# A change to a kernel

A Trainium2 kernel in Tile. Each change is traced through the code before it is run; then its result is given, and at the end why.

## The inputs

From the reference program:

~~~python
D_MODEL = 1024
BATCH = 1
SEQ = 256
DEPTH = 1
GRID_W = 64
CTX_LEN = 256
MLA_HEADS = 8
MLA_NOPE = 64
MLA_ROPE = 32
MLA_QK = MLA_NOPE + MLA_ROPE
MLA_V = 64
Q_LORA = 384
KV_LORA = 256
NA_HEADS = 8
NA_DIM = 64
NA_WIN_H = 8
NA_WIN_W = 16
MIX_WIDTH = MLA_HEADS * MLA_V + NA_HEADS * NA_DIM
Q_COLS = Q_LORA + NA_HEADS * NA_DIM
KV_COLS = KV_LORA + MLA_ROPE + 2 * NA_HEADS * NA_DIM
N_GROUPS = 4
EXPERTS_PER_GROUP = 4
N_EXPERTS = N_GROUPS * EXPERTS_PER_GROUP
TOP_K_IN_GROUP = 2
D_EXPERT = 512
Q_BLOCK = 128
ROPE_THETA = 10000.0
NORM_EPS = 1e-6
MASK_VALUE = -1e30
CHUNK = 64
D_MIX = D_MODEL
HEAD_DIM = 64
N_HEADS_A = 8
N_HEADS_B = 8
D_A = N_HEADS_A * HEAD_DIM
D_B = N_HEADS_B * HEAD_DIM
SG_BLOCK = 128
D_FF = 2816
CONV_W = 3
EPS = 1e-6
D_IN = 2 * D_A + 3 * D_B + N_HEADS_B
_drawn_inputs = setup_inputs
def setup_inputs(seed=0):
    out = dict(first_inputs(seed))
    for name, value in second_inputs(seed + 1).items():
        if name != "x":
            out[name + "_2"] = value
    return out
def setup_inputs(seed=0):
    import zlib
    import numpy as np
    out = dict(_drawn_inputs(seed))
    spreads = {}
    factors = {'b_mod': 2.728,
     'norm_attn_g': 8.0,
     'norm_ffn_g': 4.956,
     'q_a_norm_g': 8.0,
     'kv_a_norm_g': 8.0,
     'na_rel_bias': 4.467,
     'b_router_group': 8.0,
     'b_router_expert': 8.0,
     'norm_mix_g_2': 3.508,
     'sg_ln_g_2': 7.938,
     'norm_ffn_g_2': 11.191,
     'b_conv_2': 22.955,
     'norm_final_g_2': 21.554,
     'sg_b_2': 3.254}
    for name, (base, spread) in spreads.items():
        noise = np.random.default_rng([zlib.crc32(name.encode()), seed]).standard_normal(out[name].shape)
        drawn = base * np.exp(spread * noise) if base else spread * noise
        out[name] = __import__('jax').numpy.asarray(drawn.astype(out[name].dtype))
    for name, factor in factors.items():
        out[name] = (out[name] * factor).astype(out[name].dtype)
    return out
~~~

## The kernel

This version passes the check below. Parts that the changes do not touch are left out, as marked.

~~~python
import math
from contextlib import ExitStack
import numpy as np
import concourse.bass as bass
import concourse.tile as tile
from concourse import mybir
F32 = mybir.dt.float32
F32R = mybir.dt.float32r
I32 = mybir.dt.int32
AF = mybir.ActivationFunctionType
OP = mybir.AluOpType
AX = mybir.AxisListType
PSUM = bass.MemoryType.PSUM
P = 128
D = 1024
KD = 8
T = 256
EPS = 1e-6
NEG = -1e30
NE = 16
CAP = 64
# ... lines 22 to 26 left out
        self.at, self.parts, self.n = {}, [], 0
# ... lines 28 to 32 left out
        self.at[name] = (self.n, self.n + a.shape[1])
# ... lines 34 to 37 left out
def _consts():
    c, ca, cz = Cols(), Cols(), Cols()
    f = np.float32
    c.add("ident", np.eye(P, dtype=f))
# ... lines 42 to 62 left out
    c.add("slot", np.broadcast_to(np.arange(CAP, dtype=f) - f(1000.0), (P, CAP)))
# ... lines 64 to 83 left out
NA_MOD = [0, 2, 4, 6, 8, 10, 12, 14]
MOD_END = 3
MOD_END1 = 1
NA_FROM = 8
MLA_MOD = []
MLA_MOE = [1, 1, 1, 1, 1, 1, 1, 1, 0, 0, 0, 0, 1, 1]
ON_POOL = (5, 7)
PRE_AT = (0, 2)
# ... lines 92 to 97 stand in the diff
DELAY_FROM = NF - 2
LASTCUT = 94
KIND = [1] * 9 + [0, 0, 1, 0, 0, 2, 2, 2, 3, 3, 4, 1]
FIRST = "m0 m1 w0 w3"
WARM = 30
EARLY = ("x0 j4 g0 x1 r0 c0 s0 h0 pA g1 j1 c1 h1 pB A0 g2 A1 c2 h2 g3 B0 B1 c3 h3 A2 B2 pC g4 C0 C1 B3 c4 g5 h4 A3 C2 A4 c5 h5 B4 C3 g6 A5 c6 g7 h6 B5 C4 l0 A6 c7 h7 "
         "B6 C5 B7 A7 C6 C7")
MANUAL = {mybir.EngineType.PE}
# ... lines 106 to 108 left out
def layout(i):
# ... lines 110 to 158 left out
    we = np.empty((NE, 6, P, 2048), np.float32)
    we[:, 0:2] = g["w_gate"][0].reshape(NE, 2, 4, P, 512).transpose(0, 1, 3, 2, 4).reshape(NE, 2, P, 2048)
    we[:, 2:4] = g["w_up"][0].reshape(NE, 2, 4, P, 512).transpose(0, 1, 3, 2, 4).reshape(NE, 2, P, 2048)
    we[:, 4:6] = g["w_down"][0].reshape(NE, 2, 2, P, 1024).transpose(0, 1, 3, 2, 4).reshape(NE, 2, P, 2048)
    out["wE"] = we
# ... lines 164 to 179 left out
    out["gfin"] = np.ascontiguousarray(g["norm_final_g_2"].reshape(1, D))
    return out
def build(tc, xT, cT, consts, constsA, constsZ, vec, wmod, wA, relb, wE, wC, sgw, sgb, sgln, gfin, out, dbg=None):
# ... lines 183 to 185 left out
    mm = nc.tensor.matmul
# ... lines 187 to 190 left out
    with ExitStack() as top:
        def pool(st, name, bufs=1, side="left", **kw):
# ... lines 193 to 199 left out
        psp = top.enter_context(tc.tile_pool(name="psp", bufs=8, space=PSUM))
        top.enter_context(tc.manual_schedule(engines=MANUAL))
        X = cp.tile([P, KD, T], F32, name="X")
# ... lines 203 to 206 left out
        nc.sync.dma_start(X, xT)
        nc.gpsimd.dma_start(C[:, :ccut], consts[:, :ccut])
        ones = cp.tile([P, P], F32, name="ones")
        nc.vector.memset(ones, 1.0)
# ... lines 211 to 216 left out
        nc.scalar.activation(junk, eps, AF.Silu)
# ... lines 218 to 223 left out
        ident = cst("ident")
# ... lines 225 to 228 left out
        def bank():
            return psp.tile([P, 512], F32, name=nm_("b"), tag="b")
        order_only = mybir.DependencyInfo(mybir.DependencyClass.NoSync, mybir.DependencyReason.DATA)
        complete = mybir.DependencyInfo(mybir.DependencyClass.Sync, mybir.DependencyReason.DATA)
        last = [None]
        after = [None]
# ... lines 235 to 237 left out
        def queue(d):
            if last[0] is not None:
                tc.add_manual_dep(d.ins, last[0].ins.name, order_only, reason="loads in order")
            last[0] = d
# ... lines 242 to 244 left out
        def load(src, n=2048, pl=None, cuts=1):
            t = (pl or rawp).tile([P, 2048], F32, name=nm_("raw"), tag="raw")
# ... lines 247 to 253 left out
        def halves(raw, n=2048, slots=None, step=1024, on=None):
            out = []
            for a in range(0, n, step):
# ... lines 257 to 261 left out
                else:
                    hl = slots.tile([P, 2048], F32R, name=nm_("whl"), tag="raw")
                h, l = hl[:, :1024], hl[:, 1024:]
                hc = nc.scalar.copy(h[:, : b - a], raw[:, a:b])
                after[0] = (on or nc.vector).tensor_sub(l[:, : b - a], raw[:, a:b], h[:, : b - a])
                if lowdep:
                    follow(after[0], lowdep[1])
                    if a:
                        follow(hc, lowdep[0])
                if hold:
# ... lines 272 to 274 left out
                    follow(hc, g[0])
# ... lines 276 to 285 left out
        def moe_chunk(i):
            p, r = divmod(i, 12)
            return wE[2 * p + r % 2, r // 2]
# ... lines 289 to 294 left out
        def rstd_cols(sums, n, col):
            nb = sums.shape[-1] // P
            pc = bank()
            for b in range(nb):
                mm(pc[:, b:b + 1], sums[:, b * P:(b + 1) * P], ones[:, 0:1], start=True, stop=True)
            return nc.scalar.activation(col, pc[:, :nb], AF.Sqrt, bias=eps, scale=1.0 / n), nc.vector.reciprocal(col, col)
        def spread(col):
            nb = col.shape[-1]
            pb = bank()
            for b in range(nb):
                mm(pb[:, b * P:(b + 1) * P], col[:, b:b + 1].to_broadcast([P, P]), ident, start=True, stop=True)
            return pb
        sr = ExitStack()
        with ExitStack() as sa:
            ap = pool(sa, "ap")
            big = pool(sr, "big", bufs=BIG, side="right")
            def bigt(shape, name, dt=F32):
                n = int(np.prod(shape[1:]))
                t = big.tile([P, 2048], dt, name=name, tag="raw")
                t = t[:shape[0], :n]
                if len(shape) == 3:
                    return t.rearrange("p (a b) -> p a b", a=shape[1])
                if len(shape) == 4:
                    return t.rearrange("p (a b c) -> p a b c", a=shape[1], b=shape[2])
                return t
            mod2 = cp.tile([P, 32], F32, name="mod2")
# ... lines 321 to 328 left out
            def mod_mm(i, raw):
                hf, k = divmod(i, KD)
                if k == 0:
                    pmod[hf] = bank()
                for j in range(4):
                    mm(pmod[hf][32 * j:32 * j + 32], sil[:, k], raw[:, j * 512:(j + 1) * 512], start=k == 0, stop=k == KD - 1)
# ... lines 335 to 338 left out
            def mod_end(hf):
                while due and due[0][0] < KD * (hf + 1):
                    mod_mm(*due.pop(0))
                rows = ar.tile([P, 512], F32, name=f"rm{hf}", tag="rm", bufs=1)
                nc.vector.tensor_copy(rows, pmod[hf])
                return lambda: mod_cols(hf, rows)
            def mod_cols(hf, rows):
                pt = bank()
                for i in range(4):
                    nc.tensor.transpose(pt[:, i * P:(i + 1) * P], rows[:, i * P:(i + 1) * P], ident)
                src = pt.rearrange("p (i j w) -> p j i w", i=4, w=32)[:, :, :, 0]
                o = hf * 16
                nc.vector.tensor_add(mod2[:, o:o + 16].rearrange("p (j i) -> p j i", i=4), src,
                                     vv("b_mod")[:, 16 + o:32 + o].rearrange("p (j i) -> p j i", i=4))
            oH, oL = pairhl("o")
            with ExitStack() as sp:
                pp = pool(sp, "pp")
                pr = pool(sp, "pr", bufs=2)
                CX = bigt([P, KD, T], "CX")
# ... lines 358 to 364 left out
                silu = nc.scalar.activation(sil[:, :, 0:2], vv("cond").rearrange("p (k r) -> p k r", r=2), AF.Silu)
                pj = bank()
                for k in range(WARM):
                    mm(pj[:, :P], ones, ones, start=True, stop=True)
                sqs_, d = [], silu
                for i, src in enumerate((X, CX)):
                    sq = bigt([P, KD, T], f"sq{i}")
# ... lines 372 to 384 left out
                def sums(i):
                    for b in range(2):
                        for k in range(1 + i):
                            mm(pcol[:, 2 * i + b:2 * i + b + 1], sqs_[i][:, k, b * P:(b + 1) * P], ones[:, 0:1],
                               start=i + b == 0, stop=i + b + k == 3)
                def busy(n):
                    for _ in range(n):
                        mm(pj[:, :T], ones, X[:, 0], start=True, stop=True)
                r1 = pp.tile([P, 768], F32, name="r1", tag="rows3")[:, :512]
                rs_ = [r1]
                def spread_r1(_):
                    rs_[0] = spread(col)
                def rest(_):
# ... lines 398 to 400 left out
                def rstd_first(_):
                    nc.scalar.activation(col, pcol[:, 0:4], AF.Sqrt, bias=eps, scale=1.0 / D)
                    nc.vector.reciprocal(col, col)
                hHt = [bigt([P, 4, 512], f"hH{i}", F32R) for i in range(2)]
                hLt = [bigt([P, 4, 512], f"hL{i}", F32R) for i in range(2)]
# ... lines 406 to 412 left out
                def gemv(c):
                    raw = mraw[c] if c in mraw else load(wmod[c])
                    pms[c] = bank()
                    for k in range(KD):
                        j = 32 * (k % 4)
                        mm(pms[c][j:j + 32, 0:256], sil[:, k], raw[:, k * 256:(k + 1) * 256], start=k < 4, stop=k >= 4)
                def cols(c):
# ... lines 420 to 427 left out
                    nc.vector.tensor_scalar(G[:, c, 2:4], pc[:, 2:4], bs[:, c:c + 1], gA[:, c:c + 1], op0=OP.add, op1=OP.mult)
                def operand(c):
                    d = pr.tile([P, 512], F32, name=f"d{c}", tag="d", bufs=2)
                    r = rs_[0] if c < 2 else r1
                    nc.vector.tensor_mul(d[:, :T], X[:, c], r[:, :T])
                    nc.vector.tensor_mul(d[:, T:], CX[:, c], r[:, T:])
                    acts.append(nc.scalar.activation(d[:, :T], d[:, :T], AF.Identity, scale=G[:, c, 2:3], bias=G[:, c, 0:1]))
                    nc.vector.tensor_scalar(d[:, T:], d[:, T:], G[:, c, 3:4], G[:, c, 1:2], op0=OP.mult, op1=OP.add)
# ... lines 436 to 439 left out
                def ready_w(group):
                    c = {"A": 0, "B": 3, "C": 4}[group]
                    raw = wraw[c] if c in wraw else load(wA[c])
                    lowdep[:] = ops[len(ops) - 1]
                    early[group] = [(hl, bank()) for hl in halves(raw, slots=None if c == 0 else big)]
# ... lines 445 to 498 left out
                for c, g in enumerate("BC"):
                    for j, (hl, ps) in enumerate(early[g]):
                        for hh in range(2):
                            h = 2 * (2 * c + j) + hh
                            own, other = slice(64 * hh, 64 * hh + 64), slice(64 - 64 * hh, 128 - 64 * hh)
# ... lines 504 to 525 left out
                for i, bt in enumerate((bigt([P, 2048], "bias"), bigt([P, 1024], "biasL"))):
                    n = (32, 16)[i]
                    bw = bt.rearrange("p (r c) -> p r c", c=64)
                    for r in range(2):
                        src = bass.AP(relb.tensor, offset=(4 * i + 1 - r) * 8 * BW + 63, ap=[[56 * BW - 1, 64], [BW, n], [1, 64]])
                        d = nc.gpsimd.dma_start(bw[64 * r:64 * r + 64], src)
                        tc.add_manual_dep(d.ins, ops[KD - 1][0].ins.name, complete, reason="behind the first weights")
                    nc.vector.tensor_add(bw, bw, cstA("win").unsqueeze(1).to_broadcast([P, n, 64]))
                    bias.append(bt.rearrange("p (r h c) -> p r h c", h=8, c=64))
                pv = [bank() for _ in range(4)]
                for c in range(4):
# ... lines 537 to 542 left out
                    for kk in range(2):
                        k = 2 * c + kk
                        s = slice(kk * 512, (kk + 1) * 512)
                        for b in range(4):
                            tb = slice(b * P, (b + 1) * P)
# ... lines 548 to 550 left out
                for c in range(2):
                    for j, hl in enumerate(split(wA[5 + c])):
                        ps = proj(hl, 0, T)
                        for hh in range(2):
                            rw = slice(64 * hh, 64 * hh + 64)
                            other = slice(64 - 64 * hh, 128 - 64 * hh)
                            h = 2 * (2 * c + j) + hh
                            for to in (rw, other):
                                nc.scalar.activation(NQH[to, h], ps[rw, :T], AF.Copy, scale=0.125)
                                nc.vector.scalar_tensor_tensor(NQL[to, h], ps[rw, :T], 0.125, NQH[rw, h], op0=OP.mult, op1=OP.subtract)
# ... lines 561 to 564 left out
            KM = [bigt([96, 4, 512], f"KM{i}") for i in range(2)]
            VM = bigt([P, 4, 512], "VM")
            QM = bigt([96, 8, T], "QM")
            for km in KM:
                nc.vector.tensor_copy(km[64:96], kr[0:32].unsqueeze(1).to_broadcast([32, 4, 512]))
            lexp = [None]
            def softmax(ps, n):
                nm = ar.tile([P, 1], F32, name=nm_("nm"), tag="nm", bufs=3)
                nc.vector.tensor_reduce(nm, ps, axis=AX.X, op=OP.max, negate=True)
                rs = ar.tile([P, 1], F32, name=nm_("rs"), tag="rs", bufs=3)
                pt = ar.tile([P, 512], F32, name=nm_("P"), tag="P", bufs=LEAD + 1)
                lexp[0] = nc.scalar.activation(pt[:, :n], ps, AF.Exp, bias=nm, accum_out=rs)
                nc.vector.reciprocal(rs, rs)
                after[0] = nc.vector.tensor_scalar(pt[:, :n], pt[:, :n], rs, None, op0=OP.mult)
                return pt
            class Unit:
                def __init__(self, pair, na, b, hh, group):
                    self.pair, self.na, self.b, self.hh, self.group = pair, na, b, hh, group
                def scores(self):
                    pair, b, hh = self.pair, self.b, self.hh
                    h = 2 * pair + hh
                    tb = slice(b * P, (b + 1) * P)
# ... lines 587 to 600 left out
                def turn(self):
                    pt = bank()
                    for kb in range(4):
                        nc.tensor.transpose(pt[:, kb * P:(kb + 1) * P], self.p[:, kb * P:(kb + 1) * P], ident)
                    self.pS = ar.tile([P, 512], F32, name=nm_("pS"), tag="pS", bufs=4)
                    nc.scalar.copy(self.pS, pt)
            def values(ua, ub):
                pair, b, na = ua.pair, ua.b, ua.na
                tb = slice(b * P, (b + 1) * P)
# ... lines 610 to 648 left out
            def ukv_v(b):
                ps = bank()
                tb = slice(b * P, (b + 1) * P)
# ... lines 652 to 656 left out
            def uq(g):
                ws_ = halves(load(wA[10 + g], 1152), 1152, step=768)
                for b in range(2):
                    pqs[b, g] = bank()
                    tb = slice(b * P, (b + 1) * P)
# ... lines 662 to 667 left out
            def uq_rope(b, g):
                cb = cs[:, b:b + 1].to_broadcast([P, 4, 16])
                sb_ = sn[:, b:b + 1].to_broadcast([P, 4, 16])
# ... lines 671 to 682 left out
            def uq_turn(b, g):
                pt = bank()
                for j in range(4):
                    nc.tensor.transpose(pt[:96, j * P:(j + 1) * P], qts[b, g][:, j], ident)
# ... lines 687 to 715 left out
            bigB = [None]
# ... lines 717 to 719 left out
            def moe_next():
# ... lines 721 to 726 left out
                pl, tag = {1: (big, "raw"), 2: (bigB[-1], "raw"), 3: (wp, "w"), 4: (ho, "tL")}[kind]
                t = pl.tile([P, 2048], F32, name=nm_("raw"), tag=tag)
# ... lines 729 to 735 left out
            def w_out_tile(c0, ks, m, then=None):
                if m % 4 == 0 and c0 + m // 4 not in ws:
                    ws[c0 + m // 4] = halves(w_raw[c0 + m // 4])
                h, l = ws[c0 + m // 4][(m % 4) // 2]
                ps = bank()
                for i, k in enumerate(ks):
                    s = slice((m % 2) * 512 + i * P, (m % 2) * 512 + (i + 1) * P)
                    mm3(ps[:, :T], (h[:, s], l[:, s]), (oH[:, k], oL[:, k]), i == 0, i == 3)
                nc.vector.scalar_tensor_tensor(X[:, m], ps[:, :T], mod2[:, m:m + 1], X[:, m], op0=OP.mult, op1=OP.add)
            def mla_every(i):
                if i in MLA_MOD:
                    mod_step(NA_FROM + len(NA_MOD) + MLA_MOD.index(i))
                for _ in range(MLA_MOE[i] if i < len(MLA_MOE) else 0):
# ... lines 749 to 758 left out
        bigB.append(pool(sb, "bigB", bufs=3))
        mix = bigt([P, 2048], "mix")
# ... lines 761 to 764 left out
        nc.vector.scalar_tensor_tensor(G2, mod2[:, 16:24], 1.0, vv("norm_ffn_g"), op0=OP.add, op1=OP.mult)
        ws[14], ws[15] = halves(w_raw[14]), halves(w_raw[15], slots=bigB[-1])
        wr = vv("w_router").rearrange("p (k n) -> p k n", n=20)
        wrG = sgt[:, 0:160].rearrange("p (k n) -> p k n", n=20)
        nc.vector.tensor_mul(wrG, wr, G2.unsqueeze(2).to_broadcast([P, KD, 20]))
        wrS = sgt[:, 160:320].rearrange("p (k n) -> p k n", n=20)
        nc.vector.tensor_mul(wrS, wr, mod2[:, 8:16].unsqueeze(2).to_broadcast([P, KD, 20]))
        lg0 = bp.tile([P, 20], F32, name="lg0")
        nc.vector.tensor_reduce(lg0, wrS.rearrange("p k n -> p n k"), axis=AX.X, op=OP.add)
        lgs = [bank(), bank()]
        tks = {}
        acc2 = mix[:, 0:T]
        sqs = [mix[:, T:2 * T], mix[:, 2 * T:3 * T]]
        def tile_end(m):
            for b in range(2):
                xb = X[:, m, b * P:(b + 1) * P]
                mm(lgs[b][:, 0:20], xb, wrG[:, m], start=m == 0, stop=m == KD - 1)
        for m in range(8):
# ... lines 783 to 785 left out
            if m == 0:
                nc.scalar.activation(acc2, X[:, m], AF.Square)
            else:
                sq = sqs[m % 2]
                nc.scalar.activation(sq, X[:, m], AF.Square)
                if m < 7:
                    nc.gpsimd.tensor_add(acc2, acc2, sq)
        tile_end(KD - 1)
        for b in range(2):
            mm(lgs[b][:, 32:33], acc2[:, b * P:(b + 1) * P], ones[:, 0:1], start=True, stop=False)
            mm(lgs[b][:, 32:33], sq[:, b * P:(b + 1) * P], ones[:, 0:1], start=False, stop=True)
        pl0 = bank()
        mm(pl0[:, 0:20], ones, lg0, start=True, stop=True)
        nc.vector.tensor_add(lg0, pl0[:, 0:20], vv("b_router"))
        for g in range(2):
            for b in range(2):
                tks[g, b] = bank()
                for k in range(4):
                    nc.tensor.transpose(tks[g, b][:, k * P:(k + 1) * P], X[:, 4 * g + k, b * P:(b + 1) * P], ident)
        ready.extend(moe_next() for _ in range(len(KIND) - moe_q[0]))
        dump("x1", X)
        with sb:
            def small(shape, name, dt=F32):
                return bp.tile([P] + shape, dt, name=name)
            def bc(ap_, n):
                return ap_.unsqueeze(len(ap_.shape)).to_broadcast(list(ap_.shape) + [n])
            col = small([2], "colB")
            for b in range(2):
                sq_ = nc.scalar.activation(col[:, b:b + 1], lgs[b][:, 32:33], AF.Sqrt, bias=eps, scale=1.0 / D)
# ... lines 815 to 817 left out
            for b in range(2):
                nc.vector.scalar_tensor_tensor(L[:, b].rearrange("p g j -> p (g j)"), lgs[b][:, 0:20], col[:, b:b + 1], lg0, op0=OP.mult, op1=OP.add)
# ... lines 820 to 823 left out
            nc.vector.tensor_reduce(mx_, L, axis=AX.X, op=OP.max)
            nc.vector.tensor_sub(L, L, bc(mx_, 4))
            lexp[0] = nc.scalar.activation(ex, L, AF.Exp)
            hT = ho.tile([P, 2, D], F32, name="hT", tag="tH")
            for g in range(2):
                for b in range(2):
                    follow(nc.scalar.activation(hT[:, b, g * 512:(g + 1) * 512], tks[g, b], AF.Copy, scale=col[:, b:b + 1]), lexp[0])
            e1 = small([2, 5, 4], "e1")
            nc.vector.scalar_tensor_tensor(e1, L, 0.0, prio, op0=OP.is_ge, op1=OP.mult)
            nc.vector.tensor_reduce(mx_, e1, axis=AX.X, op=OP.max)
# ... lines 834 to 836 left out
            nc.vector.scalar_tensor_tensor(d2, oh, NEG, L, op0=OP.mult, op1=OP.add)
            mx2 = small([2, 5], "mx2")
            nc.vector.tensor_reduce(mx2, d2, axis=AX.X, op=OP.max)
            nc.vector.tensor_tensor(e1, d2, bc(mx2, 4), op=OP.is_equal)
            nc.vector.tensor_mul(e1, e1, prio)
            nc.vector.tensor_reduce(mx2, e1, axis=AX.X, op=OP.max)
            nc.vector.tensor_tensor(e1, e1, bc(mx2, 4), op=OP.is_equal)
            nc.vector.tensor_add(e1, e1, oh)
            goh = oh[:, :, 0, :]
            top, exe = e1[:, :, 1:5], ex[:, :, 1:5]
            sel = small([2, 4, 4], "sel")
            nc.vector.tensor_mul(sel, top, bc(goh, 4))
# ... lines 849 to 854 stand in the diff
            nc.vector.scalar_tensor_tensor(place, sel, -1000.0, rk[:, 0:32].rearrange("p (b n) -> p b n", b=2), op0=OP.mult, op1=OP.add)
            slot = cst("slot")
            SS = {}
            def slots_of(p):
                SS[p] = mix[:, 1536 + p % 2 * 256:1792 + p % 2 * 256].rearrange("p (b e s) -> p b e s", b=2, e=2)
                for b in range(2):
                    nc.vector.tensor_tensor(SS[p][:, b], bc(place[:, b, 2 * p:2 * p + 2], CAP),
                                            slot.unsqueeze(1).to_broadcast([P, 2, CAP]), op=OP.is_equal)
                SS[p] = SS[p].rearrange("p b e s -> p b (e s)")
# ... lines 864 to 867 left out
            nc.vector.tensor_reduce(den[:, :, 1:5], comb, axis=AX.X, op=OP.add)
            nc.vector.tensor_reduce(den[:, :, 0:1], ex[:, :, 0:1], axis=AX.X, op=OP.add)
# ... lines 870 to 872 left out
            nc.vector.tensor_mul(cw, cw, den[:, :, 0:1].to_broadcast([P, 2, 4]))
            nc.vector.tensor_mul(comb, comb, bc(cw, 4))
            comb = comb.rearrange("p b g j -> p b (g j)")
            def late_routing():
                rk2 = bank()
                mm(rk2[:, 0:16], ones, sel[:, 0], start=True, stop=False)
                mm(rk2[:, 0:16], ones, sel[:, 1], start=False, stop=True)
                most = small([1], "most")
                nc.vector.tensor_reduce(most, rk2[:, 0:16], axis=AX.X, op=OP.max)
                nc.vector.tensor_copy(mosti, most)
                over = d2.rearrange("p b g j -> p (b g j)")[:, :32].rearrange("p (b n) -> p b n", b=2)
                nc.vector.scalar_tensor_tensor(over, place, float(CAP) - 1000.0, comb, op0=OP.is_ge, op1=OP.mult)
                ovT = sgt[:16, :T]
                ot = bank()
                for b in range(2):
                    nc.tensor.transpose(ot[:16, b * P:(b + 1) * P], over[:, b], ident)
                nc.vector.tensor_copy(ovT, ot[:16, :T])
                nc.gpsimd.dma_start(ovD, ovT)
                dump("comb", comb)
            mosti = small([1], "mosti", I32)
            ovD = tc.dram_tile([16, T], F32, name="ovD")
            pend = None
            def combine(yH, yL, ST, then=None):
                for m in range(KD):
# ... lines 897 to 901 left out
                    if m % 2 == 1:
                        for mi in (m - 1, m):
                            e = nc.vector.scalar_tensor_tensor(X[:, mi], ps[:, (mi % 2) * T:(mi % 2 + 1) * T], mod2[:, 24 + mi:25 + mi], X[:, mi],
                                                               op0=OP.mult, op1=OP.add)
# ... lines 906 to 909 left out
            def freed(*ends):
                used.extend(ends)
                for _ in ends:
                    if moe_q[0] < 12 * 8:
                        ready.append(moe_next())
            YY = bigt([P, 2, D], "YY", F32R)
            yH, yL = YY[:, 0], YY[:, 1]
            def affine(dst, src, k, on_vector):
                if on_vector:
                    nc.vector.tensor_scalar(dst, src, G2[:, k:k + 1], mod2[:, 8 + k:9 + k], op0=OP.mult, op1=OP.add)
                else:
                    nc.scalar.activation(dst, src, AF.Identity, scale=G2[:, k:k + 1], bias=mod2[:, 8 + k:9 + k])
            def gather(p):
                for g in range(2):
                    ps = bank()
                    for k in range(4):
                        for b in range(2):
                            d = (4 * g + k) * P
# ... lines 928 to 937 stand in the diff
                            s = slice(kk * 512, (kk + 1) * 512)
                            la = mm(ps[0:64], XE[:, k, 0:64], wa[:, s], start=k == 0, stop=k == KD - 1)
                            lb = mm(ps[64:128], XE[:, k, 64:128], wb[:, s], start=k == 0, stop=k == KD - 1)
                        freed(la, lb)
# ... lines 942 to 948 stand in the diff
                for b in range(2):
                    mm(aux[:, 256:272], SS[p][:, b], comb[:, b], start=b == 0, stop=b == 1)
                ST = br.tile([P, T], F32R, name=f"ST{p}", tag="ST")
                nc.vector.tensor_copy(ST, aux[:, :T])
                wt = br.tile([P, 1], F32, name=f"wt{p}", tag="wt")
                nc.vector.tensor_copy(wt[0:64], aux[0:64, 256 + 2 * p:257 + 2 * p])
                nc.vector.tensor_copy(wt[64:128], aux[64:128, 257 + 2 * p:258 + 2 * p])
# ... lines 956 to 962 stand in the diff
                nc.scalar.activation(sg, pg, AF.Silu)
                hd = sgt.rearrange("p (f t) -> p f t", f=4)
                for hf in range(2):
                    o = slice(hf * 256, hf * 256 + 256)
                    nc.vector.scalar_tensor_tensor(sg[:, o], sg[:, o], wt, pu[:, o], op0=OP.mult, op1=OP.mult)
                for hf in range(2):
                    o = slice(hf * 256, hf * 256 + 256)
                    pt = bank()[:, :256]
                    for i in range(2):
                        nc.tensor.transpose(pt[:, i * P:(i + 1) * P], hd[:, 2 * hf + i], ident)
# ... lines 973 to 977 left out
                for hf in range(2):
                    wa, wb = next_pair()
                    for ff in range(2):
                        f = 2 * hf + ff
                        for n in range(2):
                            s = slice(ff * D + n * 512, ff * D + (n + 1) * 512)
                            la = mm(pd[n][0:64], hd[:, f, 0:64], wa[:, s], start=f == 0, stop=f == 3)
                            lb = mm(pd[n][64:128], hd[:, f, 64:128], wb[:, s], start=f == 0, stop=f == 3)
                    freed(la, lb)
                for n in range(2):
                    o = slice(n * 512, (n + 1) * 512)
                    ylast = (nc.scalar.copy(yH[:, o], pd[n]), nc.vector.tensor_sub(yL[:, o], pd[n], yH[:, o]))
# ... lines 990 to 1035 stand in the diff
            hlast = list(ylast)
            def pre_high(i):
                hl = wp.tile([P, 2048], F32R, name=nm_("w"), tag="w")
                pre.append((hl[:, :1024], hl[:, 1024:]))
                return nc.scalar.copy(pre[i][0], raw0[:, i * 1024:(i + 1) * 1024])
            def pre_low(i, on):
                return on.tensor_sub(pre[i][1], raw0[:, i * 1024:(i + 1) * 1024], pre[i][0])
            def operands(k, e):
                if k in PRE_AT:
                    follow(pre_high(PRE_AT.index(k)), hlast[0])
                follow(e, hlast[1])
                hlast[0] = nc.scalar.activation(hH[:, k], X[:, k], AF.Copy, scale=gFM[:, k:k + 1])
# ... lines 1048 to 1057 left out
            for k in range(KD):
                if k in ON_POOL:
                    xg = sqs[ON_POOL.index(k) % 2]
                    nc.gpsimd.tensor_mul(xg, X[:, k], gFM[:, k:k + 1].to_broadcast([P, T]))
                    nc.gpsimd.tensor_sub(hL[:, k], xg, hH[:, k])
                else:
                    d = nc.vector.scalar_tensor_tensor(hL[:, k], X[:, k], gFM[:, k:k + 1], hH[:, k], op0=OP.mult, op1=OP.subtract)
# ... lines 1065 to 1068 left out
        dump("x2", X)
        sr.close()
        with ExitStack() as sc:
# ... lines 1072 to 1077 left out
            cr = pool(mst, "cr1", bufs=2)
# ... lines 1079 to 1085 left out
            def proj2_pair(wa, wb, lag):
                ps = [bank(), bank()]
                for _, i, k in sorted([(k, 0, k) for k in range(KD)] + [(k + lag, 1, k) for k in range(KD)]):
                    h, l = (wa, wb)[i]
                    s = slice(k * P, (k + 1) * P)
# ... lines 1091 to 1098 left out
            def proj2(hl):
                ps = bank()
                h, l = hl
                for k in range(KD):
                    s = slice(k * P, (k + 1) * P)
                    mm3(ps[:, :T], (h[:, s], l[:, s]), (hH[:, k], hL[:, k]), k == 0, k == KD - 1)
                return ps
            def tokproj(c0, meanwhile={}):
                pw = [bank(), bank()]
                for c in range(2):
                    ch = csplit(c0 + c)
                    for kk in range(4):
                        k = 4 * c + kk
                        h, l = ch[kk // 2]
                        s = slice((kk % 2) * 512, (kk % 2 + 1) * 512)
                        for b in range(2):
                            tb = slice(b * P, (b + 1) * P)
# ... lines 1116 to 1120 left out
            nc.gpsimd.dma_start(lnr, sgln[0:1].to_broadcast([P, 512]))
            sbr = mx.tile([P, 4, P], F32, name="sbr")
            sbv = sgb.rearrange("(j two) t -> two j t", two=2)
            for r in range(2):
                nc.gpsimd.dma_start(sbr[64 * r:64 * r + 64], sbv[r:r + 1].to_broadcast([64, 4, P]))
# ... lines 1126 to 1140 left out
            acc2 = mx.tile([P, 2, T], F32, name="acc2z")
            def squares(k):
                sq = acc2 if k == 0 else dec.rearrange("p a b -> p (a b)")[:, (k % 6) * 512:(k % 6 + 1) * 512].rearrange("p (a b) -> p a b", a=2)
                nc.scalar.activation(sq[:, 0], X[:, k], AF.Square)
                nc.scalar.activation(sq[:, 1], X[:, k], AF.Square, scale=gF[:, k:k + 1])
                if k:
                    nc.vector.tensor_add(acc2, acc2, sq)
# ... lines 1148 to 1154 left out
            for k in range(KD):
                s = slice(k * 8, (k + 1) * 8)
# ... lines 1157 to 1161 left out
            def norms():
                pc = bank()
                for i in range(2):
                    for b in range(2):
                        mm(pc[:, 2 * i + b:2 * i + b + 1], acc2[:, i, b * P:(b + 1) * P], ones[:, 0:1], start=True, stop=True)
                nc.vector.tensor_scalar(r1c, pc[:, 0:2], 1.0 / D, EPS, op0=OP.mult, op1=OP.add)
                nc.vector.tensor_scalar(rzc, pc[:, 2:4], 1.0 / D, None, op0=OP.mult)
                nc.vector.scalar_tensor_tensor(rzc, r1c, EPS, rzc, op0=OP.mult, op1=OP.add)
                nc.scalar.activation(rc, rc, AF.Sqrt)
                nc.vector.reciprocal(rc, rc)
            def norms_spread():
# ... lines 1173 to 1175 left out
                for j in range(4):
                    nc.vector.scalar_tensor_tensor(q[:, j], pqs[j][:, :T], 0.125, rz, op0=OP.mult, op1=OP.mult)
# ... lines 1178 to 1182 left out
            nc.vector.scalar_tensor_tensor(ab, fl, -1.0, fl, op0=OP.mult, op1=OP.max)
            nc.scalar.activation(ab, ab, AF.Exp, scale=-1.0)
            nc.scalar.activation(ab, ab, AF.Ln, bias=ones[0:8, 0:1])
# ... lines 1186 to 1196 left out
            def decay_turn():
                pt = bank()
                for b in range(2):
                    nc.tensor.transpose(pt[:, b * 8:(b + 1) * 8], ls[:, b * P:(b + 1) * P], ident[:8, :8])
# ... lines 1201 to 1213 left out
            def decay(h):
                pb = bank()
                for i in range(2):
                    mm(pb[:, i * T:(i + 1) * T], pick[:, h + i:h + i + 1].to_broadcast([40, P]), cs, start=True, stop=True)
# ... lines 1218 to 1222 left out
                nc.gpsimd.tensor_add(dv, dv, causal.unsqueeze(1).unsqueeze(1).to_broadcast([P, 2, 2, P]))
# ... lines 1224 to 1229 left out
            def gate_tok(pw):
# ... lines 1231 to 1234 left out
                nc.vector.tensor_reduce(st, va, axis=AX.X, op=OP.add)
                nc.vector.tensor_scalar(st, st, -1.0 / 64, None, op0=OP.mult)
# ... lines 1237 to 1240 left out
                nc.vector.tensor_reduce(sv, vs, axis=AX.X, op=OP.add)
# ... lines 1242 to 1244 left out
                nc.gpsimd.tensor_mul(va.rearrange("p (b g) d -> p b (g d)", b=2), va.rearrange("p (b g) d -> p b (g d)", b=2),
                                     lnr.unsqueeze(1).to_broadcast([P, 2, 512]))
# ... lines 1247 to 1257 left out
            def scores(j):
                rs = cr.tile([P, 2, 2], F32, name=nm_("rs"), tag="rs", bufs=4)
                nm = cr.tile([P, 2, 2], F32, name=nm_("nm"), tag="nm", bufs=4)
                pr = prs[j] = cr.tile([P, 2, 384], F32, name=nm_("sc"), tag="sc", bufs=4)
                pss_ = [bank(), bank()]
                for b in range(2):
                    for hh in range(2):
                        rw = slice(64 * hh, 64 * hh + 64)
# ... lines 1266 to 1268 left out
                for b in range(2):
                    v = pr[:, :, b * P:b * P + (b + 1) * P]
                    nc.vector.tensor_reduce(nm[:, b], v, axis=AX.X, op=OP.max, negate=True)
# ... lines 1272 to 1275 left out
            def turn_p(j):
                pts[j] = []
                for hh in range(2):
                    pT = bank()
                    for i in range(3):
                        nc.tensor.transpose(pT[:, i * P:(i + 1) * P], prs[j][:, hh, i * P:(i + 1) * P], ident)
                    pS = cr.tile([P, 384], F32, name=nm_("pSc"), tag="pS", bufs=4)
                    lastp[0] = nc.scalar.copy(pS, pT[:, :384])
                    pts[j].append(pS)
            def values_p(j):
                po = bank()
                for i in range(3):
                    for hh in range(2):
                        h = 2 * j + hh
                        rw = slice(64 * hh, 64 * hh + 64)
# ... lines 1291 to 1301 left out
            def gating(j):
# ... lines 1303 to 1307 left out
                ga = cr.tile([P, T], F32, name=f"ga{j}", tag="ga")
                nc.vector.tensor_add(ga.rearrange("p (b t) -> p b t", b=2), ps[:, :T].rearrange("p (b t) -> p b t", b=2),
                                     sbr[:, j:j + 1].to_broadcast([P, 2, P]))
# ... lines 1311 to 1325 left out
            pss = [bank() for _ in range(4)]
            def w_out_part(i, part):
                h, l = wt[i]
                for k in range(4 * part, 4 * part + 4):
                    s = slice(k * P, (k + 1) * P)
# ... lines 1331 to 1336 left out
            for k in range(KD):
                nc.vector.scalar_tensor_tensor(X[:, k], X[:, k], gF[:, k:k + 1], r1, op0=OP.mult, op1=OP.mult)
            dump("y1", X)
# ... lines 1340 to 1342 left out
            for c in range(0, 4, 2):
                if c:
                    wt = csplit(10 + c) + csplit(11 + c)
                    pss = [bank() for _ in range(4)]
                for i in range(4):
# ... lines 1348 to 1351 left out
                    nc.vector.tensor_add(X[:, m], X[:, m], pss[i][:, :T])
                    flast = (nc.scalar.activation(fH[:, m], X[:, m], AF.Copy, scale=gN[:, m:m + 1]),
                             nc.vector.scalar_tensor_tensor(fL[:, m], X[:, m], gN[:, m:m + 1], fH[:, m], op0=OP.mult, op1=OP.subtract))
                    slast = square_sum(sums, m, X[:, m], cr, "sqs")
                    if m == 4:
                        hold[:] = [flast]
            dump("x3", X)
            colD = cp.tile([P, 2], F32, name="colD")
            yo = [[bank(), bank()] for _ in range(2)]
            for k in range(KD):
                for b in range(2):
                    mm(yo[b][k // 4][:, (k % 4) * P:(k % 4 + 1) * P], X[:, k, b * P:(b + 1) * P], ident, start=k % 4 == 0, stop=False)
            pc = bank()
            for b in range(2):
                mm(pc[:, b:b + 1], sums[:, b * P:(b + 1) * P], ones[:, 0:1], start=True, stop=True)
            sq_ = nc.scalar.activation(colD, pc[:, 0:2], AF.Sqrt, bias=eps, scale=1.0 / D)
            nc.vector.reciprocal(colD, colD)
            warm(AF.Silu, sq_)
            mst.close()
            cc = pool(sc, "c2")
            cr = pool(sc, "cr2", bufs=2)
# ... lines 1373 to 1376 left out
            gfr = cc.tile([P, D], F32, name="gfr")
            nc.gpsimd.dma_start(gfr, gfin[0:1].to_broadcast([P, D]))
# ... lines 1379 to 1404 left out
            wd = [None]
# ... lines 1406 to 1461 left out
~~~

## The check

Each version is built for the chip and then run in the instruction-level simulator with its race detector on. The run must end, and the outputs must be finite and agree with the reference within bounds. A version can fail by a data race, a semaphore race, a deadlock, NaN or inf, wrong values, a read of memory that it has not written, or a refusal by the build. The simulator fills memory that was never written with NaN and refuses most reads of bytes that still belong to an earlier tile. Tile gives a tile its slot at its first write; tiles of one tag take their slots in the order in which the code first writes them, while other ready work may be reordered; a deadlock over slots is found when the kernel is built. The race detector takes semaphore waits and drains, with what follows from them, as order. Queue order serves between TensorE's matmuls and transposes, except in the row-tile case below; on another engine it does not order a compute instruction's write after an earlier compute instruction's read, whatever the distance. It also counts as data races, when nothing orders them, two engines on one PSUM bank and 32-partition quadrant, reads included; two matmuls from different row tiles of one tiling mode into one bank and quadrant; and two Pool instructions in which different Q7 cores both read or both write the same 16 partitions, the cores being counted from each operand's start partition. A wait on an engine's compute instruction covers its earlier compute instructions. Most reads of SBUF or PSUM bytes last written under another tensor's name are refused, padding included.

## Change 1, to the kernel above

~~~diff
--- before.py
+++ after.py
@@ -92,6 +92,7 @@
 PRE_LAG = 2
 DECAY_AT = ['', '', 't', 'c', '', 'd0', 'd4', '']
 WARM_Z = 8
+WARM_R = 4
 NORM_AT = (0, 2)
 ATTEND = ['d2 s0 g1 g0 s1', 'd6 g2 g3', 's2', 's3', '', '', '', '']
 LAG = 2
@@ -849,6 +850,8 @@
             self_ = sel.rearrange("p b g j -> p (b g j)")
             sel = sel.rearrange("p b g j -> p b (g j)")
             rk = bank()
+            for k in range(WARM_R):
+                mm(rk[:, 0:T], ones, acc2, start=True, stop=True)
             mm(rk[:, 0:32], cst("before"), self_, start=True, stop=False)
             mm(rk[:, 16:32], ones, sel[:, 0], start=False, stop=True)
             place = small([2, 16], "place")
@@ -928,10 +931,52 @@
                             mm(ps[:, k * P:(k + 1) * P], hT[:, b, d:d + P], SS[p][:, b], start=b == 0, stop=b == 1)
                     for k in range(4):
                         affine(XE[:, 4 * g + k], ps[:, k * P:(k + 1) * P], 4 * g + k, k % 2)
+            def overflow():
+                last[0] = None
+                with tc.If(n_most > CAP):
+                    spare = [bigB[-1].tile([P, 2048], F32, name=f"spare{c}", tag="raw") for c in range(3)]
+                    H2f, fw = spare[0].rearrange("p (k t) -> p k t", k=KD), spare[1:]
+                    for k in range(KD):
+                        ps = bank()
+                        for b in range(2):
+                            nc.tensor.transpose(ps[:, b * P:(b + 1) * P], hT[:, b, k * P:(k + 1) * P], ident)
+                        affine(H2f[:, k], ps[:, :T], k, False)
+                    hc = bigt([P, 5, T], "hc")
+                    hid, cr = hc[:, 0:4], hc[:, 4]
+                    with tc.For_i(0, NE, 1) as e:
+                        nc.gpsimd.dma_start(cr, ovD[bass.ds(e, 1)].to_broadcast([P, T]))
+                        def dload(c):
+                            t = fw[c % 2]
+                            nc.sync.dma_start(t, wE[bass.ds(e, 1), c].rearrange("o p n -> p (o n)"))
+                            return t
+                        wg = [dload(0), dload(1)]
+                        for f in range(4):
+                            pg = bank()
+                            for k in range(KD):
+                                s = slice((k % 4) * 512 + f * P, (k % 4) * 512 + (f + 1) * P)
+                                mm(pg[:, :T], wg[k // 4][:, s], H2f[:, k], start=k == 0, stop=k == KD - 1)
+                            nc.scalar.activation(hid[:, f], pg[:, :T], AF.Silu)
+                        wu = [dload(2), dload(3)]
+                        for f in range(4):
+                            pu = bank()
+                            for k in range(KD):
+                                s = slice((k % 4) * 512 + f * P, (k % 4) * 512 + (f + 1) * P)
+                                mm(pu[:, :T], wu[k // 4][:, s], H2f[:, k], start=k == 0, stop=k == KD - 1)
+                            nc.vector.tensor_mul(hid[:, f], hid[:, f], pu[:, :T])
+                            nc.vector.tensor_mul(hid[:, f], hid[:, f], cr)
+                        wd = [dload(4), dload(5)]
+                        for m in range(KD):
+                            ps = bank()
+                            for f in range(4):
+                                s = slice((f % 2) * D + m * P, (f % 2) * D + (m + 1) * P)
+                                mm(ps[:, :T], wd[f // 2][:, s], hid[:, f], start=f == 0, stop=f == 3)
+                            nc.vector.scalar_tensor_tensor(X[:, m], ps[:, :T], mod2[:, 24 + m:25 + m], X[:, m], op0=OP.mult, op1=OP.add)
             gather(0)
             for p in range(8):
-                def pairmm(ps, c0):
+                def pairmm(ps, between=None):
                     for hf in range(2):
+                        if hf and between:
+                            between()
                         wa, wb = next_pair()
                         for kk in range(4):
                             k = 4 * hf + kk
@@ -942,7 +987,7 @@
                 if p == 1:
                     late_routing()
                 pg = bank()
-                pairmm(pg, 0)
+                pairmm(pg, overflow if p == 7 else None)
                 aux = bank()
                 for b in range(2):
                     nc.tensor.transpose(aux[:, b * P:(b + 1) * P], SS[p][:, b], ident)
@@ -956,7 +1001,7 @@
                 pu = bank()
                 if p == 7:
                     combine(*pend)
-                pairmm(pu, 2)
+                pairmm(pu)
                 if 0 < p < 7:
                     combine(*pend)
                 sg = sgt
@@ -990,46 +1035,6 @@
                 pend = (yH, yL, ST)
                 if p == 2:
                     n_most = nc.values_load(mosti[0:1, 0:1], min_val=0, max_val=T)
-                if p == 6:
-                    last[0] = None
-                    with tc.If(n_most > CAP):
-                        spare = [bigB[-1].tile([P, 2048], F32, name=f"spare{c}", tag="raw") for c in range(3)]
-                        H2f, fw = spare[0].rearrange("p (k t) -> p k t", k=KD), spare[1:]
-                        for k in range(KD):
-                            ps = bank()
-                            for b in range(2):
-                                nc.tensor.transpose(ps[:, b * P:(b + 1) * P], hT[:, b, k * P:(k + 1) * P], ident)
-                            affine(H2f[:, k], ps[:, :T], k, False)
-                        hc = bigt([P, 5, T], "hc")
-                        hid, cr = hc[:, 0:4], hc[:, 4]
-                        with tc.For_i(0, NE, 1) as e:
-                            nc.gpsimd.dma_start(cr, ovD[bass.ds(e, 1)].to_broadcast([P, T]))
-                            def dload(c):
-                                t = fw[c % 2]
-                                nc.sync.dma_start(t, wE[bass.ds(e, 1), c].rearrange("o p n -> p (o n)"))
-                                return t
-                            wg = [dload(0), dload(1)]
-                            for f in range(4):
-                                pg = bank()
-                                for k in range(KD):
-                                    s = slice((k % 4) * 512 + f * P, (k % 4) * 512 + (f + 1) * P)
-                                    mm(pg[:, :T], wg[k // 4][:, s], H2f[:, k], start=k == 0, stop=k == KD - 1)
-                                nc.scalar.activation(hid[:, f], pg[:, :T], AF.Silu)
-                            wu = [dload(2), dload(3)]
-                            for f in range(4):
-                                pu = bank()
-                                for k in range(KD):
-                                    s = slice((k % 4) * 512 + f * P, (k % 4) * 512 + (f + 1) * P)
-                                    mm(pu[:, :T], wu[k // 4][:, s], H2f[:, k], start=k == 0, stop=k == KD - 1)
-                                nc.vector.tensor_mul(hid[:, f], hid[:, f], pu[:, :T])
-                                nc.vector.tensor_mul(hid[:, f], hid[:, f], cr)
-                            wd = [dload(4), dload(5)]
-                            for m in range(KD):
-                                ps = bank()
-                                for f in range(4):
-                                    s = slice((f % 2) * D + m * P, (f % 2) * D + (m + 1) * P)
-                                    mm(ps[:, :T], wd[f // 2][:, s], hid[:, f], start=f == 0, stop=f == 3)
-                                nc.vector.scalar_tensor_tensor(X[:, m], ps[:, :T], mod2[:, 24 + m:25 + m], X[:, m], op0=OP.mult, op1=OP.add)
             hH, hL = pairhl("z")
             pre = []
             raw0 = load(wC[0], cuts=2)
~~~

### Trace

1. The hunks, in order.
- Hunk 1 adds the constant `WARM_R = 4`.
- Hunk 2 adds four matmuls `mm(rk[:, 0:T], ones, acc2, start=True, stop=True)` into the bank `rk` (tag "b"), reading `ones` and `acc2 = mix[:, 0:T]`, ahead of the two rank matmuls.
- Hunk 3 wraps the `tc.If(n_most > CAP)` block in `overflow()`, and gives `pairmm` a callback `between`, called before the `hf == 1` half. It touches `bigB[-1]` and `big` (tag "raw"), tag "b", `X`, `hT`, `ovD`, `last`.
- Hunk 4 calls `overflow` in the middle of the gate matmuls into `pg` at p = 7.
- Hunk 5 drops the argument 2 from the `pu` call.
- Hunk 6 removes the block from the end of trip p = 6.

2. The warm matmuls as operands. `ones` is [128, 128] F32 in SBUF, `acc2` is [128, 256] F32 in SBUF, the output is 256 fp32 columns, 1 KiB of a 2 KiB bank. Who writes `acc2`? `nc.scalar.activation(acc2, X[:, m], AF.Square)` at m = 0 fills all 256 columns under the name `mix`, and GpSimd adds m = 1..6. `slots_of` writes `mix[:, 1536:1792]` and `mix[:, 1792:2048]`, `sqs` covers 256:768, so columns 0:256 keep the sums of squares. The read is of written, finite bytes.

3. Does the warm result leak into the ranks? The Trainium skill, page "PSUM — Partial Sum Buffer", states that a first matmul clears the written-bits of the whole bank on the quadrants it writes and then overwrites its own columns, and that matmuls complete in program order. The warm matmuls set bits on columns 0:256. `mm(rk[:, 0:32], cst("before"), self_, start=True, stop=False)` clears them on all four quadrants and overwrites 0:32; the next matmul adds into 16:32, where bits are set again. `place` reads `rk[:, 0:32]` only. Columns 32:256 hold stale sums that no printed line reads. All six matmuls use 128 rows, so no second row tile enters the bank.

4. Slot order for `rk`. Its first write no longer waits for `sel`. Banks live just before: `lgs` (2), `pl0`, `tks` (4), seven in all, so `rk` is the eighth of `bufs=8`. Any earlier holder is released by Scalar or Vector readers of matmuls written before the warm ones, so TensorE waits on nothing that stands behind it. TensorE's neighbours are the `tks` transposes and the rank matmul, same as before.

5. The signature. The printed lines of `pairmm` use `next_pair()`, `k = 4 * hf + kk`, `s` and `freed(la, lb)`; `c0` appears in none of them, and the diff context joins the printed lines 938 onward without a gap. `pairmm(pu)` has `between=None`, so `if hf and between` is false. `n_most` is bound at p = 2 in the enclosing function and is read by `overflow` at p = 7, after binding. `pg`, `pu`, `wd`, `cr`, `ps` are now local to `overflow`, so the outer `pg` of p = 7 is not rebound.

6. The weight stream. `moe_chunk(i)` gives pair p chunks 12p to 12p+11; pair 7 owns 84..95. `len(KIND)` is 9 + 12 = 21, so 21 chunks are queued ahead, and each `freed(la, lb)` queues two more while `moe_q[0] < 96`. After six calls per trip, the count after trip p is min(96, 21 + 12(p+1)): 33 after p = 0, 69 after p = 3, 93 after p = 5, 96 during p = 6. So at the old place all of 84..95 were loaded or queued and none consumed: 12 live chunks. At the new place 84 and 85 have been read by the hf = 0 matmuls: 10 live. No `moe_next()` follows either place.

7. Can the block get its SBUF slots? It needs all three slots of `bigB` (`bufs=3`, three `spare` tiles) and one slot of `big` for `hc`. A chunk of 86..95 held in `bigB` would be released only by matmuls after the block, and the block is scheduled as one unit, which would be a cycle. The set live at the new place, 86..95, is a subset of the set live at the old place, 84..95, and their loads are written before both places in unchanged order. The choice of `kind` for chunks past 21 is left out (lines 721 to 726), as is `BIG`. Between the two places the printed lines allocate nothing with tag "raw"; `late_routing` runs at p = 1 only. The move removes holders and adds none.

8. PSUM across the block. New: `pg` of p = 7 is first written at hf = 0, k = 0..3, and stays live through the block, so the block cycles seven slots instead of eight. It asks for 8 banks for the transposes, then 4 + 4 + 8 in the loop body, each released by its own `affine`, `Silu`, `tensor_mul` or `scalar_tensor_tensor` inside the block. Other holders: `pd[0..1]` of p = 6 are read by `ylast`, and the `gather` banks by `affine`, all written before the block. Could a bank of the block land on `pg`? The tile is unreleased until `nc.scalar.activation(sg, pg, AF.Silu)`, and two live tiles do not share a bank. One free slot would suffice for progress; seven are there.

9. The open group. `mm(ps[0:64], ..., start=k == 0, stop=k == KD - 1)` and its partner on 64:128 write quadrants 0-1 and 2-3 of `pg`. After k = 3 the bits are set on all 512 columns. The same skill page says a first matmul clears only the bank that holds its output, and that bits stay set until such a matmul covers that bank and quadrant. The block's `start=True` matmuls go to other banks, so k = 4..7 add onto the partial sums whether the branch is taken or not. What the builder does with a group that spans an `If` is left out; the Trainium skill does not say.

10. Data of the block. `hT` is written before the loop, under tag "tH", and only read at p = 7. `ovD` is written in `late_routing` at p = 1. The updates `X[:, m] += ps * mod2[:, 24 + m]` stand after `combine` of pair 5 (trip 6) and before `combine(*pend)` of pair 6, which at p = 7 follows `pu = bank()`: the same place in the order of `X` writes as before. `XE`, read on both sides of the block, is not touched by it.

11. Waits that move. `last[0] = None` now runs a half-step later; by step 6 no load is queued in between, and the next is `raw0 = load(wC[0], cuts=2)`, which sees `None` as before. The block's boundary now falls after four pairs of matmuls that depend on chunks 84, 85 and `XE`, all produced by lines written earlier, so entry to the block waits on nothing behind it.

12. Weighing. No printed line yields a certain fault. The riskiest new access is the resumed accumulation into `pg` at k = 4 after the block; `start=k == 0` keeps it an add, and the tile's life to the `Silu` read keeps the block out of its bank. Second is the slot demand of the block, which step 7 shows no larger in SBUF and step 8 shows satisfiable in PSUM. A build-time deadlock or refusal over a tile live across the `If` remains possible but is not shown. The forecast is a pass.

Verdict before the run: it passes the check (chance of passing: 80 in 100).

### Result

The version deadlocked.

~~~text
DeadlockException: Deadlock detected!
Tile b569_3652 (needed by I-3648, BassTileConditionalBlock from kernel.py::936) is waiting for a slot of tag 'b' of pool 'psp' (bufs=8); only 1 of that tag's slots is held (by b568_3639), but this control-flow block can't start until as many are free as its body uses.
If the tiles on a line above must be live at the same time, raise bufs= for their tag or give some of them another tag.
  line 1463, in kernel: with tile.TileContext(nc, **TCARGS) as tc:
~~~

## Trying a fix

The message says that `b569_3652`, needed by the conditional block, waits for a slot of tag 'b' in `psp` (bufs=8). Only `b568_3639` holds one, but the block cannot start until as many slots are free as its body uses. `b568` is likely the `pg` of p = 7, live from the hf = 0 matmuls to its `Silu`. The body calls `bank()` 8 times for the transposes and 16 times in the loop body, so it cycles all 8 slots, and 7 are free. Its holder is released only after the block: a cycle. `pairmm(pg, overflow if p == 7 else None)` sets it off; step 8 took one free slot to suffice. The body must use at most 7 slots. Moving the call before `pg` would undo the change, so the body shall reuse four banks of its own.

~~~diff
--- before.py
+++ after.py
@@ -937,6 +937,7 @@
                     spare = [bigB[-1].tile([P, 2048], F32, name=f"spare{c}", tag="raw") for c in range(3)]
                     H2f, fw = spare[0].rearrange("p (k t) -> p k t", k=KD), spare[1:]
+                    four = [bank() for _ in range(4)]
                     for k in range(KD):
-                        ps = bank()
+                        ps = four[k % 4]
                         for b in range(2):
                             nc.tensor.transpose(ps[:, b * P:(b + 1) * P], hT[:, b, k * P:(k + 1) * P], ident)
@@ -952,5 +953,5 @@
                         wg = [dload(0), dload(1)]
                         for f in range(4):
-                            pg = bank()
+                            pg = four[f]
                             for k in range(KD):
                                 s = slice((k % 4) * 512 + f * P, (k % 4) * 512 + (f + 1) * P)
@@ -959,5 +960,5 @@
                         wu = [dload(2), dload(3)]
                         for f in range(4):
-                            pu = bank()
+                            pu = four[f]
                             for k in range(KD):
                                 s = slice((k % 4) * 512 + f * P, (k % 4) * 512 + (f + 1) * P)
@@ -967,5 +968,5 @@
                         wd = [dload(4), dload(5)]
                         for m in range(KD):
-                            ps = bank()
+                            ps = four[m % 4]
                             for f in range(4):
                                 s = slice((f % 2) * D + m * P, (f % 2) * D + (m + 1) * P)
~~~

The body now has four tiles of tag 'b', first written by the transposes and kept through the loop; with `pg` that makes five of eight. Each reuse of a bank follows its reader, an order which Tile tracks, and every group starts with `start=True` or is a transpose. The new risk is four PSUM tiles carried into `For_i`, as `H2f` already is in SBUF. A refusal over `bigB` slots or the open group in `pg` may have been hidden. A pass is likely. Chance of passing: 82 in 100.

The patched version passed the check.

The pass confirms that the block fits beside `pg` once its body uses four banks, and neither `bigB` nor the open group in `pg` failed the check; the patched version was not run on a chip. That `b568` is `pg` follows from the code and the message together: the matmuls write `pg` before the block and again after it, so its slot is held, and the message names one holder only. The patch cures the fault and keeps the call inside the gate matmuls. Its cost is a tighter order inside the block, where a group waits for the reader of the fourth group before it.

## Why change 1 failed

The rule that decides the case comes from the message: a control-flow block whose tiles of a tag are all allocated and first written in its body starts only when as many slots of that tag are free as its body uses, up to `bufs`, so it does not take them one at a time as straight-line code does.

Before the change the same 24 `bank()` calls stood at the end of trip p = 6, where no printed line reads, after the block, a bank written before it, so all eight slots could come free.

On a chip. The build stops while the instructions are being ordered, so no program exists and nothing reaches a chip.

The trace in hindsight. Step 8 reached the place and closed it wrongly: "One free slot would suffice for progress; seven are there." It assumed that a conditional block takes slots one at a time, as straight-line code does. Step 7 had already treated the block as one unit and counted its whole demand on `bigB`; step 8 listed the calls for tag "b" but never set that demand as a whole against the free slots. Its "the block cycles seven slots instead of eight" is false too, since the block cannot start on seven. The exact entry rule appears only in the message, but the printed code gives the count, and that count marked the one demand which the move had made harder.

Step 11's "entry to the block waits on nothing behind it" is false, since entry waits for the slot of `pg`. Step 12's "satisfiable in PSUM" falls with step 8. The open group of step 9 stands in the patched version too, which passes the check.

To carry over. When a control-flow block such as `tc.If` is moved, or a tile comes to live across one, count per tag the tiles its body allocates, up to `bufs`, and add the tiles of that tag that, like `pg` here, are first written before the block, not touched by it and still used after it; the sum must not exceed `bufs`.
